# A change to a kernel

A Trainium2 kernel in raw Bass. Each change is traced through the code before it is run; then its result is given, and at the end why.

## The inputs

From the reference program:

~~~python
D_MODEL = 1024
BATCH = 1
SEQ = 256
DEPTH = 2
HEAD_DIM = 64
H_A = 4
H_B = 4
H_C = 8
D_MIX = (H_A + H_B + H_C) * HEAD_DIM
IDX_HEADS = 8
IDX_DIM = 64
TOPK_MAX = 256
DILATIONS = ((128, 1), (512, 4), (2048, 16))
Q_BLOCK = 128
D_FF = 2816
N_MOD = 9
IN_COLS = 3 * D_MIX + IDX_HEADS * IDX_DIM + IDX_DIM + IDX_HEADS
EPS = 1e-6
kernel_name = 'hybrid_dsa_stickbreak_dilated_macaron_adaln'
_drawn_inputs = setup_inputs
def setup_inputs(seed: int = 0) -> dict:
    key = jax.random.key(seed)
    ks = jax.random.split(key, 24)
    f32 = jnp.float32
    L, D = DEPTH, D_MODEL
    def nrm(k, shape, scale):
        return jax.random.normal(k, shape, f32) * scale
    def gain(k, shape):
        return 1.0 + 0.05 * jax.random.normal(k, shape, f32)
    return {
        'x': nrm(ks[0], (BATCH, SEQ, D), 1.0),
        'c': nrm(ks[1], (BATCH, D), 1.0),
        'w_ada': nrm(ks[2], (L, D, N_MOD * D), 0.5 * D ** -0.5),
        'b_ada': nrm(ks[3], (L, N_MOD * D), 0.02),
        'norm_ffn1': gain(ks[4], (L, D)),
        'w_gate1': nrm(ks[5], (L, D, D_FF), D ** -0.5),
        'w_up1': nrm(ks[6], (L, D, D_FF), D ** -0.5),
        'w_down1': nrm(ks[7], (L, D_FF, D), D_FF ** -0.5),
        'norm_mix': gain(ks[8], (L, D)),
        'w_in': nrm(ks[9], (L, D, IN_COLS), D ** -0.5),
        'qn_a': gain(ks[10], (L, HEAD_DIM)),
        'kn_a': gain(ks[11], (L, HEAD_DIM)),
        'qn_c': gain(ks[12], (L, HEAD_DIM)),
        'kn_c': gain(ks[13], (L, HEAD_DIM)),
        'g_out': gain(ks[14], (L, D_MIX)),
        'w_out': nrm(ks[15], (L, D_MIX, D), D_MIX ** -0.5),
        'norm_ffn2': gain(ks[16], (L, D)),
        'w_gate2': nrm(ks[17], (L, D, D_FF), D ** -0.5),
        'w_up2': nrm(ks[18], (L, D, D_FF), D ** -0.5),
        'w_down2': nrm(ks[19], (L, D_FF, D), D_FF ** -0.5),
    }
def setup_inputs(seed=0):
    import zlib
    import numpy as np
    out = dict(_drawn_inputs(seed))
    spreads = {}
    factors = {'norm_ffn1': 3.479,
     'qn_a': 6.543,
     'kn_a': 7.548,
     'qn_c': 5.5,
     'kn_c': 6.939,
     'norm_ffn2': 4.286}
    for name, (base, spread) in spreads.items():
        noise = np.random.default_rng([zlib.crc32(name.encode()), seed]).standard_normal(out[name].shape)
        drawn = base * np.exp(spread * noise) if base else spread * noise
        out[name] = jnp.asarray(drawn.astype(out[name].dtype))
    for name, factor in factors.items():
        out[name] = (out[name] * factor).astype(out[name].dtype)
    return out
~~~

## The kernel

This version passes the check below. Parts that the changes do not touch are left out, as marked.

~~~python
from contextlib import ExitStack
import numpy as np
import concourse.bass as bass
from concourse import mybir
F32 = mybir.dt.float32
F32R = mybir.dt.float32r
BF16 = mybir.dt.bfloat16
I32 = mybir.dt.int32
ALU = mybir.AluOpType
ACT = mybir.ActivationFunctionType
AX_X = mybir.AxisListType.X
P = 128
HD = 64
H_A, H_B, H_C, H_I = 4, 4, 8, 8
DILATIONS = ((128, 1), (512, 4), (2048, 16))
EPS = 1e-6
NEG = -1e30
TAKEN = -3e38
CW = 256
NSLOT = 3
N_MOD = 9
GRP = 4
def slopes():
    n = H_A + H_C
    every = np.exp2(np.float32(-8.0) * np.arange(1, n + 1, dtype=np.float32) / np.float32(n))
    return [float(s) for i, s in enumerate(every) if i % 3 == 2], [float(s) for i, s in enumerate(every) if i % 3 != 2]
def build(nc, x, c, w_ada, b_ada, norm_ffn1, w_gate1, w_up1, w_down1, norm_mix, w_in, qn_a, kn_a, qn_c, kn_c,
          g_out, w_out, norm_ffn2, w_gate2, w_up2, w_down2, out):
    _, S, D = x.shape
    L = w_in.shape[0]
    FF = w_gate1.shape[2]
    KT = D // P
    TT = S // P
    NF = FF // CW
    FT = FF // P
    HALF = 512
    TOPK = min(256, S // 4)
# ... lines 38 to 40 left out
    CHUNKS = [("qi", 0), ("qi", 1), ("ki", 0), ("kc", 0), ("qc", 0), ("vc", 0), ("kb", 0), ("qb", 0),
              ("kc", 1), ("qc", 1), ("ka", 0), ("qa", 0), ("vb", 0), ("vc", 1), ("va", 0)]
    NC = len(CHUNKS)
    NORMED = [n for n, (k, _) in enumerate(CHUNKS) if k in ("ka", "qa", "kc", "qc")]
    GAIN = {"qa": 0, "ka": 1, "qc": 2, "kc": 3}
    OUT_CHUNKS = [(0, 1), (1, 1), (2, 1), (3, 1), (4, 2), (6, 2)]
    U_FFN = (0, NF + NC // NSLOT + len(OUT_CHUNKS) // NSLOT)
    U_IN = NF
    U_OUT = NF + NC // NSLOT
    U_LAYER = U_FFN[1] + NF
    ADA_L = N_MOD * D // CW
    AHEAD = 2 * D // CW
    MID = ADA_L - 3 * NF
    CT = CW // P
    assert MID == 3 and KT * N_MOD == ADA_L * CT
    ADA_PRE = 2
    ADA_TURNS = (NF + 2 + NF, NF + 1)
# ... lines 58 to 62 left out
    out_v = out.rearrange("b (t p) d -> p (b t) d", p=P)
    ctx = ExitStack()
    with ctx:
        def sb(name, shape, dt=F32):
            return ctx.enter_context(nc.sbuf_tensor(name, shape, dt))
        def sem(name):
            return ctx.enter_context(nc.semaphore(name))
        raws = sb("raw", [P, NSLOT, 8 * CW])
        raw = [raws[:, k, :] for k in range(NSLOT)]
        whi = [sb(f"whi{k}", [P, 8 * CW], F32R) for k in range(NSLOT)]
        wlo = [sb(f"wlo{k}", [P, 8 * CW], F32R) for k in range(NSLOT)]
        ada = sb("ada", [P, 2, KT, CW])
        xs = sb("xs", [P, TT, D])
        xn = sb("xn", [P, TT, D])
        hTf = sb("hTf", [P, KT, S])
        hhi = sb("hhi", [P, KT, S], F32R)
        hlo = sb("hlo", [P, KT, S], F32R)
        gate = sb("gate", [P, D])
        room = sb("room", [P, 24, S])
        sqr = sb("sqr", [P, 2, S])
        rqk = sb("rqk", [P, 2, S])
        selb = sb("selb", [P, P + S])
        kiT = sb("kiT", [P, S])
        wi = sb("wi", [P, TT, H_I])
        aliA = sb("aliA", [P, H_A, S])
        aliC = sb("aliC", [P, H_C, S])
        causal = sb("causal", [P, S])
        strictT = sb("strictT", [P, S], BF16)
        ident = sb("ident", [P, P])
        ones = sb("ones", [P, P])
        heads1 = sb("heads1", [P, P])
        upper = sb("upper", [P, P])
        zero16 = sb("zero16", [P, P], BF16)
        LG = [sb(f"LG{k}", [P, 4 * S]) for k in range(2)]
        pT = sb("pT", [P, 3, GRP, P])
# ... lines 98 to 123 left out
        GATE_HELD = (0, 3 * D, 0)
        GATE_BIAS = (0, 1, 0)
        pre_ada = [ada[:, :, :, :]] + [raws[:, 0:2, :].rearrange("p a (k n) -> p a k n", k=KT), heads[:, :, :].rearrange("p (a k) n -> p a k n", a=2)] + [ada[:, :, :, :]]
        pre_acc = [acc[:, 0:2, :]] + [w.rearrange("p (a n) -> p a n", a=2) for w in (gate[:, 0:HALF], gate[:, HALF:D], eb[:, 0:HALF])]
        rows = vs[0:N_MOD + 4, :, :]
        score = acc
# ... lines 130 to 146 left out
        PS = [ctx.enter_context(nc.psum_tensor(f"bank{i}", [P, HALF], F32)) for i in range(8)]
        DB = PS[0:4]
        GB, UB0, UB1, SB_ = PS[4], PS[5], PS[6], PS[7]
        PROJ = [PS[0], PS[1], PS[7]]
        EVEN, ODD, SSB, TRB, PVB = PS[3], PS[4], PS[2], PS[5], PS[6]
        CUM = (PS[2], PS[0], PS[1])
# ... lines 153 to 182 left out
        silu_ready = sem("silu_ready")
        u_done = sem("u_done")
        gu_ready = sem("gu_ready")
        guhi_ready = sem("guhi_ready")
# ... lines 187 to 211 left out
        PAIRS = ["rel0", "rel1", "rel2", "C00", "C01", "Z0", "Z1", "C10", "C11", "A0", "A1"]
        SOFT = ["C00", "C01", "C10", "C11", "A0", "A1"]
        TRS = [(s, b) for s in SOFT for b in range(int(s[-1]) + 1)]
        PVS = ["C00", "C01", "C10", "B0", "C11", "B1", "A0", "A1"]
        PAIR_READS = PAIRS[3:]
        TPB = ((PS[4], PS[5]), (PS[6], PS[7]))
        GATES = ((PS[4], PS[5]), (PS[2], PS[3]), (PS[4], PS[5]))
        LATE = ("A1",)
        LOGITS = [LG[0], LG[1], zf[:, GRP * (S + P):KT * S], LG[0], LG[1], eb]
        TR_BANK = [PS[7] if tr in (("C11", 1), ("A1", 0)) else TRB for tr in TRS]
        PV_BANK = [PS[2] if job in ("B0", "B1", "A1") else PVB for job in PVS]
        def last_in_bank(banks, n):
            return max([m + 1 for m in range(n) if banks[m] is banks[n]], default=0)
        def in_pair(job):
            return (PS[0], PS[1]) if job in LATE else (EVEN, ODD)
        def width(job):
            return P * (int(job[-1]) + 1)
        def logits_of(job):
            return LOGITS[SOFT.index(job)][:, 0:GRP * width(job)].rearrange("p (h s) -> p h s", h=GRP)
        def chunk_cols(w, n=CW):
            return w[:, :].rearrange("p (k n) -> p k n", k=8)[:, :, 0:n]
        def at_cols(start, n):
            return slice(start, start + n) if isinstance(start, int) else bass.ds(start, n)
        def turn(l, n):
            return l * U_LAYER + n
        def copied(n):
            return sum(m not in NORMED for m in range(n + 1))
        def nth(l, per_layer, n):
            return l * per_layer + n
        def ada_turn(l, slot, n):
            return ADA_PRE + l * ADA_TURNS[slot] + n
        MODC_PRE = 1
        MODC_L = 4
        ACC_L = NF + MID + NF
        NB = 3
        GROUPS = [H_A * HD, H_B * HD, H_C * HD]
        NN = 4 * TT
        NORM_AT = {0: 0, 1: 1, 3: 2, 2: 3}
        @block.sync
        def _(sp):
            sp.dma_start(cT[:, :], c.rearrange("b (k p) -> p (b k)", p=P), allow_slow_non_contiguous=True).then_inc(c_in, 16)
            sp.dma_start(rows[0:N_MOD, :, :], b_ada.rearrange("l (m d) -> m l d", d=D)).then_inc(rows_in, 16)
            for n, g in enumerate((norm_ffn1, norm_mix, norm_ffn2, g_out)):
                sp.dma_start(rows[N_MOD + n:N_MOD + n + 1, :, :], g.rearrange("(a l) d -> a l d", a=1)).then_inc(rows_in, 16)
            for n, g in enumerate((qn_a, kn_a, qn_c, kn_c)):
                for half in range(2):
                    sp.dma_start(qkg[half * HD:half * HD + HD, :, n], g.rearrange("l p -> p l"),
                                 allow_slow_non_contiguous=True).then_inc(gains_in, 16)
            sp.wait_ge(ada_full[0], 16)
            sp.dma_start(xs[:, :, :], x_v).then_inc(x_in, 16)
            def fill(slot, use, dst, src, waited=False):
                if not waited:
                    sp.wait_ge(split_done[slot], use + 1)
                sp.dma_start(dst, src).then_inc(raw_full[slot], 16)
            def gate_up(use, k0, f0, wg, wu):
                fill(0, use, chunk_cols(raw[0]), wg[:, at_cols(k0, KT), at_cols(f0, CW)])
                fill(1, use, chunk_cols(raw[1]), wu[:, at_cols(k0, KT), at_cols(f0, CW)])
            def down(use, r0, wd):
                fill(2, use, raw[2][:, :].rearrange("p (k n) -> p k n", k=2), wd[:, bass.ds(r0, 2), :])
            def gate_bias(l, n):
                sp.dma_start(LG[GATE_BIAS[n]][:, :], b_ada[bass.ds(l, 1), (3 * n + 2) * D:(3 * n + 3) * D]
                             .rearrange("a d -> (a d)").partition_broadcast(P)).then_inc(bias_full[GATE_BIAS[n]], 16)
            def ffn(l, base, wg, wu, wd, *gates):
                with sp.Fori(0, NF - 1) as i:
                    use, k0, f0, r0 = (sp.snap(v) for v in (turn(l, base) + i, l * KT, i * CW + CW, l * FT + i * 2))
                    down(use, r0, wd)
                    gate_up(sp.snap(use + 1), k0, f0, wg, wu)
                for n in gates:
                    gate_bias(l, n)
                down(turn(l, base) + (NF - 1), sp.snap(l * FT + (NF - 1) * 2), wd)
            sp.wait_ge(acc_ready, 2)
            gate_up(0, 0, 0, v_gate, v_up)
            QA = CHUNKS.index(("qa", 0))
# ... lines 285 to 307 left out
            def fill(slot, turn_, row, col):
                pool.wait_ge(ada_used[slot], turn_)
                pool.dma_start(ada[:, slot, :, :], v_ada[:, row, col]).then_inc(ada_full[slot], 16)
# ... lines 311 to 334 left out
        def _(act):
            act.wait_ge(c_in, 16)
            act.activation(cT[:, :], cT[:, :], ACT.Silu).then_inc(silu_c, 1)
            def split_hi(slot, use, pieces=None):
                act.wait_ge(raw_full[slot], (use + 1) * 16)
                if pieces is None:
                    pieces = [(whi[slot][:, :], raw[slot][:, :])]
                for dst, src in pieces:
                    last = act.activation(dst, src, ACT.Copy)
                last.then_inc(hi_full[slot], 1)
            def root(t, counts):
                act.drain()
                for a, b in ((0, 1),) if len(counts) == 1 else ((0, 2), (2, 3)):
                    act.activation(rs[:, t, a:b], ss[:, t, a:b], ACT.Ln, scale=1.0 / counts[a], bias=eps[:, :])
                act.drain()
                act.activation(rs[:, t, 0:len(counts)], rs[:, t, 0:len(counts)], ACT.Exp, scale=-0.5).then_inc(rs_ready, 1)
            def boundary(l, n, x_done):
                for t in range(TT):
                    act.wait_ge(x_ready, x_done + t + 1)
                    act.activation(xn[:, t, :], xs[:, t, :], ACT.Square, accum_out=ss[:, t, 0:1])
                    root(t, [D])
                if n in (0, 2):
                    act.preload_act_table(ACT.Silu)
                high_of_h(l, n)
            def high_of_h(l, n):
                if n < 3:
                    act.wait_ge(mods_ready, nth(l, NB, n + 1))
                for t in range(TT):
# ... lines 363 to 370 left out
                    act.wait_ge(hTf_ready, nth(l, NN, NORM_AT[n] * TT + t + 1))
                    act.activation(hhi[:, :, t * P:(t + 1) * P], hTf[:, :, t * P:(t + 1) * P], ACT.Copy).then_inc(hhi_ready, 1)
            def ffn_step(l, which, i, ahead, after):
                base = turn(l, U_FFN[which])
                n = nth(l, 2 * NF, which * NF) + i
                act.wait_ge(g_done, n + 1)
                act.activation(silu, GB[:, :], ACT.Silu).then_inc(silu_ready, 1)
                split_hi(2, base + i)
                for ft in range(2):
                    act.wait_ge(gu_ready, n * 2 + ft + 1)
                    act.activation(guhi[:, ft * S:(ft + 1) * S], guf[:, ft * S:(ft + 1) * S], ACT.Copy).then_inc(guhi_ready, 1)
                    if ft == 0 or ahead:
                        split_hi(ft, after + i if ahead else after)
                if not ahead:
                    split_hi(1, after)
            def ffn(l, which, after):
                with act.Fori(0, NF - 1) as i:
                    ffn_step(l, which, i, True, turn(l, U_FFN[which] + 1))
                ffn_step(l, which, NF - 1, False, turn(l, after))
                act.preload_act_table_set("natural_log_exp_and_others")
            def mix_split(l, n):
                slot = n % NSLOT
                pieces = None
                if CHUNKS[n][0] == "ki":
                    r = chunk_cols(raw[slot])
                    w = chunk_cols(whi[slot])
                    pieces = [(w[:, :, 0:HD], r[:, :, 0:HD]), (w[:, :, HD:2 * HD], r[:, :, 0:HD]),
                              (w[:, :, P:P + H_I], r[:, :, HD:HD + H_I])]
                split_hi(slot, turn(l, U_IN + n // NSLOT), pieces)
            def evacuate(l, n):
# ... lines 401 to 403 left out
                if n in NORMED:
                    act.activation(sqr[:, :, :], bank[:, :].rearrange("p (a s) -> p a s", a=2), ACT.Square).then_inc(sq_ready, 1)
                    return
                both = bank[:, :].rearrange("p (a s) -> p a s", a=2)
# ... lines 408 to 418 left out
            def inv_rms(l, n):
                j = NORMED.index(n)
                act.wait_ge(ssq_done, nth(l, len(NORMED), j + 1))
                if j >= 1:
                    act.wait_ge(proj_dve, nth(l, len(NORMED), j))
                act.activation(rqk[:, :, :], SSB[:, :].rearrange("p (a s) -> p a s", a=2), ACT.Ln, scale=1.0 / HD, bias=eps[:, :])
                act.drain()
                act.activation(rqk[:, :, :], rqk[:, :, :], ACT.Exp, scale=-0.5).then_inc(rqk_ready, 1)
            def rel_relu(l, j):
                act.wait_ge(pair_done, nth(l, len(PAIRS), j + 1))
                if j >= 2:
                    act.wait_ge(rel_used, nth(l, 3, j - 1))
                for odd in range(2):
                    last = act.activation(LG[j % 2][:, odd * HALF:(odd + 1) * HALF], (EVEN, ODD)[odd][:, :], ACT.Relu)
                last.then_inc(rel_read, 1)
            def exps(l, job):
                j = SOFT.index(job)
                act.wait_ge(logits_ready, nth(l, len(SOFT), j + 1))
                lg = logits_of(job)
                for h in range(GRP):
                    last = act.activation(lg[:, h, :], lg[:, h, :], ACT.Exp, bias=mx[:, j, h:h + 1], accum_out=sm[:, j, h:h + 1])
                last.then_inc(exps_ready, 1)
            def copy_pT(l, job, *blocks):
                for b in blocks:
                    n = TRS.index((job, b))
                    act.wait_ge(tr_done, nth(l, len(TRS), n + 1))
                    act.activation(pT[:, n % 3, :, :], TR_BANK[n][:, :].rearrange("p (h t) -> p h t", h=GRP), ACT.Copy).then_inc(pT_ready, 1)
            def softplus_log(l, st):
                z, e = ((z0, e0), (z1, e1))[st]
                act.wait_ge(pair_read, nth(l, 8, PAIR_READS.index(f"Z{st}") + 1))
                act.activation(e, z, ACT.Abs)
                act.drain()
                act.activation(e, e, ACT.Exp, scale=-1.0)
                act.drain()
                act.activation(e, e, ACT.Ln, bias=1.0).then_inc(ln_ready, 1)
            def stick_exps(l):
                for j in range(3):
                    act.wait_ge(zc_ready, nth(l, 3, j + 1))
                    part = z1 if j == 2 else z0[:, 2 * j:2 * j + 2, :]
                    act.activation(part, part, ACT.Exp).then_inc(a_ready, 1)
# ... lines 459 to 519 left out
        def _(dve):
# ... lines 521 to 562 left out
            def late_tables():
                dve.wait_ge(cols_done, 1)
                dve.tensor_copy(cols[:, :, :, :], PS[0][:, 0:L * KT * 13].rearrange("p (l k m) -> p l k m", l=L, k=KT))
                dve.wait_ge(x_in, 16)
                dve.sem_inc(x_ready, TT)
                dve.wait_ge(gains_in, 8 * 16)
                dve.drain().then_inc(tables, 1)
            def weigh_rows(sums, chunks):
                for k in range(KT):
                    if k == 0:
                        dve.tensor_scalar(sums, chunks[:, :, k, :], cT[:, 0:1], None, ALU.mult)
                    else:
                        last = dve.scalar_tensor_tensor(sums, chunks[:, :, k, :], cT[:, k:k + 1], sums, ALU.mult, ALU.add)
                    if k < KT - 1:
                        dve.drain()
                last.then_inc(acc_ready, 1)
            def weigh_ada(turns, slots, sums):
                for slot, n in zip(slots, turns):
                    dve.wait_ge(ada_full[slot], n * 16)
                weigh_rows(sums, ada[:, slots[0]:slots[-1] + 1, :, :])
                for slot in slots:
                    dve.drain().then_inc(ada_used[slot], 1)
            def weigh_mid(l, m):
                sums = acc[:, m:m + 1, :] if m < 2 else held[:, 0:CW].rearrange("p (a n) -> p a n", a=1)
                weigh_ada([ada_turn(l, m % 2, NF + m // 2 + 1)], [m % 2], sums)
            def read_modc(done, dst, bank):
                dve.wait_ge(modc_done, done)
                return dve.tensor_copy(dst, bank)
            def open_gate(l, n):
                dve.wait_ge(bias_full[GATE_BIAS[n]], 16 * (l + 1 if n == 1 else nth(l, 2, n // 2 + 1)))
                dve.wait_ge(gate_done, nth(l, NB, n + 1))
                for half in range(2):
                    cut = slice(half * HALF, (half + 1) * HALF)
                    last = dve.tensor_tensor(gate[:, cut], GATES[n][half][:, :], LG[GATE_BIAS[n]][:, cut], ALU.add)
                last.then_inc(gate_read, 1)
            def split_lo(slot, use, pieces=None):
                dve.wait_ge(hi_full[slot], use + 1)
                if pieces is None:
                    pieces = [(wlo[slot][:, :], raw[slot][:, :], whi[slot][:, :])]
                for dst, src, hi in pieces:
                    last = dve.tensor_tensor(dst, src, hi.bitcast(F32), ALU.subtract)
                last.then_inc(split_done[slot], 1)
# ... lines 605 to 619 left out
            def transposed(l, n, gain, shift):
# ... lines 621 to 628 left out
                for t in range(TT):
                    dve.wait_ge(hhi_ready, nth(l, NN, NORM_AT[n] * TT + t + 1))
                    tok = slice(t * P, (t + 1) * P)
                    dve.tensor_tensor(hlo[:, :, tok], hTf[:, :, tok], hhi[:, :, tok].bitcast(F32), ALU.subtract).then_inc(h_ready, 1)
            def modulation(l, n, sums):
                dve.drain()
                if n == 1:
                    dve.wait_ge(modc_done, MODC_PRE + nth(l, MODC_L, 1))
                dve.tensor_tensor(modAB[:, :], sums, biasL[:, 3 * n:3 * n + 2, :].rearrange("p m k -> p (m k)"), ALU.add)
                dve.drain()
                dve.scalar_tensor_tensor(modA, modA, 1.0, colL[:, :, N_MOD + n], ALU.add, ALU.mult).then_inc(mods_ready, 1)
            def boundary(l, n):
                for t in range(TT):
                    refine(l, n, t, 1, [D])
                    if n == 1 and t == 0:
                        modulation(l, 1, PS[6][:, 0:2 * KT])
                transposed(l, n, modA, modB)
            def residual(l, n):
# ... lines 647 to 649 left out
                for t in range(TT):
# ... lines 651 to 657 left out
                    else:
                        dve.scalar_tensor_tensor(xs[:, t, :], xn[:, t, :], 0.5, xs[:, t, :], ALU.mult, ALU.add).then_inc(x_ready, 1)
            def ffn_step(l, which, i, ahead, after):
                base = turn(l, U_FFN[which])
                n = nth(l, 2 * NF, which * NF) + i
                if which == 0:
                    weigh_ada([ada_turn(l, k, i + 1) for k in range(2)], [0, 1],
                              held[:, at_cols(i * (2 * CW), 2 * CW)].rearrange("p (a n) -> p a n", a=2))
                else:
                    weigh_ada([ada_turn(l, 0, NF + 2 + i + 1)], [0], held[:, at_cols(i * CW + CW, CW)].rearrange("p (a n) -> p a n", a=1))
                dve.wait_ge(hi_full[2], base + i + 1)
                dve.tensor_tensor(wlo[2][:, 0:D], raw[2][:, 0:D], whi[2][:, 0:D].bitcast(F32), ALU.subtract)
                dve.wait_ge(silu_ready, n + 1)
                for ft in range(2):
                    cut = slice(ft * S, (ft + 1) * S)
                    dve.wait_ge(u_done, n * 2 + ft + 1)
                    dve.tensor_tensor(guf[:, cut], silu[:, cut], (UB0, UB1)[ft][:, 0:S], ALU.mult).then_inc(gu_ready, 1)
                    dve.wait_ge(guhi_ready, n * 2 + ft + 1)
                    dve.tensor_tensor(gulo[:, cut], guf[:, cut], guhi[:, cut].bitcast(F32), ALU.subtract).then_inc(gulo_ready, 1)
                    if ft == 0:
                        dve.tensor_tensor(wlo[2][:, D:2 * D], raw[2][:, D:2 * D], whi[2][:, D:2 * D].bitcast(F32), ALU.subtract).then_inc(split_done[2], 1)
                split_lo(0, after + i if ahead else after)
                if ahead:
                    split_lo(1, after + i)
            def ffn(l, which, after):
                with dve.Fori(0, NF - 1) as i:
                    ffn_step(l, which, i, True, turn(l, U_FFN[which] + 1))
                ffn_step(l, which, NF - 1, False, turn(l, after))
                residual(l, 2 * which)
            def mix_split(l, n):
                slot = n % NSLOT
                pieces = None
                if CHUNKS[n][0] == "ki":
                    r, w, v = chunk_cols(raw[slot]), chunk_cols(whi[slot]), chunk_cols(wlo[slot])
                    pieces = [(v[:, :, 0:HD], r[:, :, 0:HD], w[:, :, 0:HD]), (v[:, :, HD:2 * HD], r[:, :, 0:HD], w[:, :, HD:2 * HD]),
                              (v[:, :, P:P + H_I], r[:, :, HD:HD + H_I], w[:, :, P:P + H_I])]
                split_lo(slot, turn(l, U_IN + n // NSLOT), pieces)
            def head_norm(l, n):
                kind, part = CHUNKS[n]
                j = NORMED.index(n)
                dve.wait_ge(rqk_ready, nth(l, len(NORMED), j + 1))
                dst = {"qa": qk1[:, 0:2, :], "ka": qk1[:, 2:4, :], "qc": qcT[:, 2 * part:2 * part + 2, :],
                       "kc": kcT[:, 2 * part:2 * part + 2, :]}[kind]
                both = lambda a: a.rearrange("p (a s) -> p a s", a=2)
                dve.scalar_tensor_tensor(dst, both(PROJ[n % 3][:, :]), qkgL[:, GAIN[kind]:GAIN[kind] + 1], rqk[:, :, :],
                                         ALU.mult, ALU.mult).then_inc(proj_dve, 1)
# ... lines 704 to 722 left out
            def take_top(t, rounds):
                sc = score[:, t, 0:P * (t + 1)]
                for _ in range(rounds):
                    dve.max(top8[:, :], sc)
                    dve.drain()
                    dve.match_replace(sc, top8[:, :], sc, TAKEN)
                    dve.drain()
            def select(t):
                w = P * (t + 1)
                dve.tensor_scalar(selb[:, t * P:t * P + w], score[:, t, 0:w], TAKEN, NEG, ALU.not_equal, ALU.mult)
                dve.drain()
            def logits(l, job):
# ... lines 735 to 742 left out
                for odd_, bank in enumerate((even, odd)):
                    last = dve.scalar_tensor_tensor(lg[:, odd_::2, :], bank[:, 0:2 * w].rearrange("p (h s) -> p h s", h=2), HD ** -0.5,
                                                    bias[:, odd_::2, S - w:S], ALU.mult, ALU.add)
                last.then_inc(pair_read, 1)
                dve.drain()
                if job[0] == "A":
                    t = int(job[-1])
                    dve.tensor_tensor(lg, lg, selb[:, t * P:t * P + w].unsqueeze(1).to_broadcast([P, GRP, w]), ALU.add)
                    dve.drain()
                dve.tensor_reduce(mx[:, j, :], lg, AX_X, ALU.max)
                dve.drain()
                dve.tensor_scalar(mx[:, j, :], mx[:, j, :], -1.0, None, ALU.mult).then_inc(logits_ready, 1)
            def read_out(l, job):
# ... lines 756 to 767 left out
                else:
                    dve.tensor_tensor(dst.rearrange("p (h d) -> p h d", h=GRP), src.rearrange("p (h d) -> p h d", h=GRP),
                                      rsm[:, j, :].unsqueeze(2).to_broadcast([P, GRP, HD]), ALU.mult).then_inc(o_read, 1)
            def stick_logits(l, st):
                z = (z0, z1)[st]
                w = S - st * P
                dve.wait_ge(pair_done, nth(l, len(PAIRS), PAIRS.index(f"Z{st}") + 1))
                for odd_, bank in enumerate((EVEN, ODD)):
                    last = dve.scalar_tensor_tensor(z[:, odd_::2, :], bank[:, 0:2 * w].rearrange("p (h s) -> p h s", h=2), HD ** -0.5,
                                                    strictT[:, 0:w].unsqueeze(1).to_broadcast([P, 2, w]), ALU.mult, ALU.add)
                last.then_inc(pair_read, 1)
            def softplus(l, st):
                z, e = ((z0, e0), (z1, e1))[st]
                dve.wait_ge(ln_ready, nth(l, 2, st + 1))
                dve.scalar_tensor_tensor(e, z, 0.0, e, ALU.max, ALU.add).then_inc(log1m_ready, 1)
            def minus_cum(l):
                for j in range(3):
                    part = z1 if j == 2 else z0[:, 2 * j:2 * j + 2, :]
                    dve.wait_ge(cum_done, nth(l, 3, j + 1))
                    dve.tensor_tensor(part, part, CUM[j][:, :].rearrange("p (h s) -> p h s", h=4 if j == 2 else 2), ALU.subtract).then_inc(zc_ready, 1)
# ... lines 788 to 797 left out
            dve.drain()
            with dve.Fori(0, L) as l:
                dve.tensor_copy(colL[:, :, :], cols[:, bass.ds(l, 1), :, :].rearrange("p a k m -> p (a k) m"))
                dve.tensor_copy(biasL[:, :, :], cols[:, bass.ds(l, 1), :, 0:N_MOD].rearrange("p a k m -> p m (a k)"))
# ... lines 802 to 808 left out
                for n in range(NC + 1):
# ... lines 810 to 813 left out
                    if n == 0:
                        open_gate(l, 1)
                        off = 6 * KT
                        read_modc(MODC_PRE + nth(l, MODC_L, 2), modc[:, off:off + 12], PS[1][:, 0:12]).then_inc(modc_read, 1)
                    if n in (1, 2):
                        weigh_mid(l, n - 1)
# ... lines 820 to 882 left out
                ffn(l, 1, U_LAYER)
                read_modc(MODC_PRE + nth(l, MODC_L, 4), modc[:, N_MOD * KT:(N_MOD + 2) * KT], PS[6][:, 0:2 * KT])
        @block.tensor
        def _(pe):
            pe.wait_ge(tables, 1)
            pe.wait_ge(rows_in, 5 * 16)
            for l in range(L):
                for k in range(KT):
                    o = (l * KT + k) * 13
                    last = pe.transpose(PS[0][:, o:o + 13], rows[:, l, k * P:(k + 1) * P], ident[0:13, 0:13])
            last.then_inc(cols_done, 1)
            def three(ps, l_hi, l_lo, r_hi, r_lo, first, last):
                pe.matmul(ps, l_hi, r_hi, start=first, stop=False)
                pe.matmul(ps, l_hi, r_lo, start=False, stop=False)
                return pe.matmul(ps, l_lo, r_hi, start=False, stop=last)
            def sum_ada(ready, slots, bank, at_=0, sums=acc):
                pe.wait_ge(acc_ready, ready)
                for slot in slots:
                    for j in range(CT):
                        last = pe.matmul(bank[:, at_:at_ + 1], sums[:, slot, j * P:(j + 1) * P], ones[:, 0:1], start=True, stop=True)
                        at_ += 1
                return last
            def sum_held(ready, at_, count, bank):
                pe.wait_ge(acc_ready, ready)
                for j in range(count):
                    last = pe.matmul(bank[:, j:j + 1], held[:, at_ + j * P:at_ + (j + 1) * P], ones[:, 0:1], start=True, stop=True)
                last.then_inc(modc_done, 1)
            def spread_gate(l, n, *halves):
                pe.wait_ge(acc_ready, nth(l, ACC_L, AHEAD // 2 + (2, NF, NF + MID + 3)[n]))
                for half in halves:
                    at_ = GATE_HELD[n] + half * HALF
                    last = pe.matmul(GATES[n][half][:, :], ones[:, :], held[:, at_:at_ + HALF], start=True, stop=True)
                if halves[-1] == 1:
                    last.then_inc(gate_done, 1)
            def turn_h(l, n):
                for t in range(TT):
                    for half in range(2):
                        pe.wait_ge(xn_ready, nth(l, 2 * NN, (NORM_AT[n] * TT + t) * 2 + half + 1))
                        for k in range(4):
                            kk = half * 4 + k
                            last = pe.transpose(TPB[t][half][:, k * P:(k + 1) * P], xn[:, t, kk * P:(kk + 1) * P], ident[:, :])
                        last.then_inc(tp_done, 1)
            def wait_high(l, n, t=TT - 1):
                pe.wait_ge(hhi_ready, nth(l, NN, NORM_AT[n] * TT + t + 1))
            def wait_low(l, n, t=TT - 1):
                pe.wait_ge(h_ready, nth(l, NN, NORM_AT[n] * TT + t + 1))
            def by_high(l, n, ps, wh, wl):
                for k in range(KT):
                    pe.matmul(ps, wh[:, k, :], hhi[:, k, :], start=k == 0, stop=False)
                    pe.matmul(ps, wl[:, k, :], hhi[:, k, :], start=False, stop=False)
                wait_low(l, n)
                for k in range(KT):
                    last = pe.matmul(ps, wh[:, k, :], hlo[:, k, :], start=False, stop=k == KT - 1)
                return last
            def ffn_step(l, which, i, is_last):
                use = turn(l, U_FFN[which]) + i
                n = nth(l, 2 * NF, which * NF) + i
                pe.wait_ge(split_done[0], use + 2)
                wh, wl = chunk_cols(whi[0]), chunk_cols(wlo[0])
                for ft in range(2):
                    last = by_high(l, 2 * which, GB[:, ft * S:(ft + 1) * S], wh[:, :, ft * P:(ft + 1) * P], wl[:, :, ft * P:(ft + 1) * P])
                last.then_inc(g_done, 1)
                pe.wait_ge(split_done[1], use + 2)
                wh, wl = chunk_cols(whi[1]), chunk_cols(wlo[1])
                for ft in range(2):
                    for k in range(KT):
                        last = three((UB0, UB1)[ft][:, 0:S], wh[:, k, ft * P:(ft + 1) * P], wl[:, k, ft * P:(ft + 1) * P],
                                     hhi[:, k, :], hlo[:, k, :], k == 0, k == KT - 1)
                    last.then_inc(u_done, 1)
                if is_last:
                    pe.wait_ge(silu_ready, n + 1)
                    spread_gate(l, 2 * which, 0)
                def down(ft, t, close):
                    tok = slice(ft * S + t * P, ft * S + (t + 1) * P)
                    for half in range(2):
                        w = slice(ft * D + half * HALF, ft * D + (half + 1) * HALF)
                        last = three(DB[2 * t + half][:, :], guhi[:, tok], gulo[:, tok], whi[2][:, w], wlo[2][:, w], False, close)
                    return last
                pe.wait_ge(gulo_ready, n * 2 + 1)
                if is_last:
                    spread_gate(l, 2 * which, 1)
                    down(0, 0, False)
                else:
                    for t in range(TT):
                        down(0, t, False)
                pe.wait_ge(split_done[2], use + 2)
                pe.wait_ge(gulo_ready, n * 2 + 2)
                if is_last:
                    down(1, 0, True).then_inc(d_done, 1)
                    down(0, 1, False)
                    down(1, 1, True).then_inc(d_done, 1)
                else:
                    for t in range(TT):
                        down(1, t, False)
            def ffn(l, which):
                for b in range(4):
                    if b == 3:
                        wait_high(l, 2 * which)
                    pe.matmul(DB[b][:, :], zero16[:, :], zero16[:, :].unsqueeze(1).to_broadcast([P, HALF // P, P]), start=True, stop=False)
                with pe.Fori(0, NF - 1) as i:
                    ffn_step(l, which, i, False)
                ffn_step(l, which, NF - 1, True)
            def project(l, n):
                kind, part = CHUNKS[n]
                slot = n % NSLOT
                bank = PROJ[n % 3]
                pe.wait_ge(split_done[slot], turn(l, U_IN + n // NSLOT) + 2)
                if n >= 3:
                    if n - 3 in NORMED:
                        pe.wait_ge(proj_dve, nth(l, len(NORMED), NORMED.index(n - 3) + 1))
                    else:
                        pe.wait_ge(proj_act, nth(l, NC - len(NORMED), copied(n - 3)))
                elif n == 1:
                    pe.wait_ge(modc_read, l + 1)
                wh, wl = chunk_cols(whi[slot]), chunk_cols(wlo[slot])
                if kind[0] == "v":
                    for t in range(TT):
                        tok = slice(t * P, (t + 1) * P)
                        for k in range(KT):
                            last = three(bank[:, t * CW:(t + 1) * CW], hhi[:, k, tok], hlo[:, k, tok], wh[:, k, :], wl[:, k, :], k == 0, k == KT - 1)
                else:
                    for ct in range(1 if kind == "ki" else 2):
                        if n == 0:
                            last = by_high(l, 1, bank[:, ct * S:(ct + 1) * S], wh[:, :, ct * P:(ct + 1) * P], wl[:, :, ct * P:(ct + 1) * P])
                            continue
                        for k in range(KT):
                            cut = slice(ct * P, (ct + 1) * P)
                            last = three(bank[:, ct * S:(ct + 1) * S], wh[:, k, cut], wl[:, k, cut], hhi[:, k, :], hlo[:, k, :], k == 0, k == KT - 1)
                    if kind == "ki":
                        for t in range(TT):
                            tok = slice(t * P, (t + 1) * P)
                            for k in range(KT):
                                last = three(bank[:, S + t * H_I:S + (t + 1) * H_I], hhi[:, k, tok], hlo[:, k, tok],
                                             wh[:, k, P:P + H_I], wl[:, k, P:P + H_I], k == 0, k == KT - 1)
                last.then_inc(proj_done, 1)
            def sum_squares(l, n):
                j = NORMED.index(n)
                pe.wait_ge(sq_ready, nth(l, len(NORMED), j + 1))
                if j >= 1:
                    pe.wait_ge(rqk_ready, nth(l, len(NORMED), j))
                pe.matmul(SSB[:, :].rearrange("p (a s) -> p a s", a=2), heads1[:, :], sqr[:, :, :], start=True, stop=True).then_inc(ssq_done, 1)
            def pair(l, job, products):
                j = PAIRS.index(job)
# ... lines 1026 to 1032 left out
                for n, (head, lhsT, rhs, w) in enumerate(products):
                    bank = in_pair(job)[head % 2]
                    last = pe.matmul(bank[:, (n // 2) * w:(n // 2 + 1) * w], lhsT, rhs, start=True, stop=True)
                last.then_inc(pair_done, 1)
            def head_rows(h):
                return slice((h % 2) * HD, (h % 2 + 1) * HD)
            def relevance(l, j):
                if j == 0:
                    pe.wait_ge(proj_act, nth(l, NC - len(NORMED), 3))
                t = 0 if j == 0 else 1
                tok = slice(t * P, (t + 1) * P)
                heads = {0: range(8), 1: range(4), 2: range(4, 8)}[j]
                w = P * (t + 1)
                pair(l, f"rel{j}", [(h, qk1[head_rows(h), h // 2, tok], kiT[head_rows(h), 0:w], w) for h in heads])
            def attend(l, job):
                t = int(job[-1])
                tok = slice(t * P, (t + 1) * P)
                w = width(job)
                if t == 0:
                    pe.wait_ge(proj_dve, nth(l, len(NORMED), {"C00": 2, "C10": 4, "A0": 6}[job]))
                if job[0] == "A":
                    q, k = qk1[:, 0:2, :], qk1[:, 2:4, :]
                else:
                    g = int(job[1])
                    q, k = qcT[:, 2 * g:2 * g + 2, :], kcT[:, 2 * g:2 * g + 2, :]
                pair(l, job, [(h, q[head_rows(h), h // 2, tok], k[head_rows(h), h // 2, 0:w], w) for h in range(GRP)])
            def stick(l, st):
                if st == 0:
                    pe.wait_ge(proj_act, nth(l, NC - len(NORMED), copied(7)))
                pair(l, f"Z{st}", [(h, kbT[head_rows(h), h // 2, st * P:(st + 1) * P], qbT[head_rows(h), h // 2, st * P:S], S - st * P)
                                   for h in range(GRP)])
            def cumulate(l):
                pe.wait_ge(log1m_ready, nth(l, 2, 2))
                pe.wait_ge(rqk_ready, nth(l, len(NORMED), len(NORMED)))
                pe.wait_ge(proj_act, nth(l, NC - len(NORMED), copied(NC - 2)))
                for j in range(2):
                    hs = slice(2 * j, 2 * j + 2)
                    both = CUM[j][:, :].rearrange("p (h s) -> p h s", h=2)
                    pe.matmul(both, upper[:, :], e0[:, hs, :], start=True, stop=False)
                    pe.matmul(both[:, :, P:S], ones[:, :], e1[:, hs, :], start=False, stop=True).then_inc(cum_done, 1)
                pe.matmul(CUM[2][:, :].rearrange("p (h s) -> p h s", h=4), upper[:, :], e1, start=True, stop=True).then_inc(cum_done, 1)
            def turn_probs(l, job, *blocks):
                j = SOFT.index(job)
                lg = logits_of(job)
                pe.wait_ge(exps_ready, nth(l, len(SOFT), j + 1))
                for b in blocks:
                    n = TRS.index((job, b))
                    if last_in_bank(TR_BANK, n):
                        pe.wait_ge(pT_ready, nth(l, len(TRS), last_in_bank(TR_BANK, n)))
                    elif n:
                        pe.wait_ge(proj_act, nth(l, NC - len(NORMED), NC - len(NORMED)))
                    for h in range(GRP):
                        last = pe.transpose(TR_BANK[n][:, h * P:(h + 1) * P], lg[:, h, b * P:(b + 1) * P], ident[:, :])
                    last.then_inc(tr_done, 1)
            def values(l, job):
                t = int(job[-1])
                n = PVS.index(job)
                if job[0] == "B":
                    pe.wait_ge(a_ready, nth(l, 3, 3))
                    off = H_A * HD
                    probs = lambda b, h: z1[:, h, :] if b == 1 else z0[:, h, t * P:(t + 1) * P]
                else:
                    pe.wait_ge(pT_ready, nth(l, len(TRS), TRS.index((job, t)) + 1))
                    off = 0 if job[0] == "A" else (H_A + H_B) * HD + int(job[1]) * GRP * HD
                    probs = lambda b, h: pT[:, TRS.index((job, b)) % 3, h, :]
                if last_in_bank(PV_BANK, n):
                    pe.wait_ge(o_read, nth(l, len(PVS), last_in_bank(PV_BANK, n)))
                for h in range(GRP):
                    for b in range(t + 1):
                        last = pe.matmul(PV_BANK[n][:, h * HD:(h + 1) * HD], probs(b, h), vs[:, b, off + h * HD:off + (h + 1) * HD],
                                         start=(b == 0), stop=(b == t))
                last.then_inc(pv_done, 1)
# ... lines 1105 to 1107 left out
            with pe.Fori(0, L) as l:
                turn_h(l, 0)
                ffn(l, 0)
                sum_held(nth(l, ACC_L, AHEAD // 2 + 6), D, 2 * KT, PS[6])
                turn_h(l, 1)
                spread_gate(l, 1, 0, 1)
                sum_held(nth(l, ACC_L, AHEAD // 2 + NF), 4 * D, 12, PS[1])
                wait_high(l, 1)
                for n in range(NC):
# ... lines 1117 to 1141 left out
                    if n == 13:
                        turn_probs(l, "C10", 0)
                        attend(l, "A0")
                        cumulate(l)
                values(l, "C10")
                attend(l, "A1")
                turn_probs(l, "C11", 0, 1)
                values(l, "B0")
                values(l, "C11")
                turn_probs(l, "A0", 0)
                values(l, "B1")
                values(l, "A0")
                turn_probs(l, "A1", 0, 1)
                values(l, "A1")
                turn_h(l, 3)
                for n, (k0, nk) in enumerate(OUT_CHUNKS):
                    slot = n % NSLOT
                    pe.wait_ge(split_done[slot], turn(l, U_OUT + n // NSLOT) + 2)
                    if n == 0:
                        for low in (False, True):
                            for t in range(TT):
                                (wait_low if low else wait_high)(l, 3, t)
                                tok = slice(t * P, (t + 1) * P)
                                for half in range(2):
                                    w = slice(half * HALF, (half + 1) * HALF)
                                    if low:
                                        last = pe.matmul(DB[2 * t + half][:, :], hlo[:, 0, tok], whi[slot][:, w], start=False, stop=False)
                                    else:
                                        pe.matmul(DB[2 * t + half][:, :], hhi[:, 0, tok], whi[slot][:, w], start=True, stop=False)
                                        pe.matmul(DB[2 * t + half][:, :], hhi[:, 0, tok], wlo[slot][:, w], start=False, stop=False)
                        last.then_inc(out_done, 1)
                        continue
                    for t in range(TT):
                        for k in range(nk):
                            kt = k0 + k
                            tok = slice(t * P, (t + 1) * P)
                            for half in range(2):
                                w = slice(k * D + half * HALF, k * D + (half + 1) * HALF)
                                last = three(DB[2 * t + half][:, :], hhi[:, kt, tok], hlo[:, kt, tok], whi[slot][:, w], wlo[slot][:, w],
                                             False, kt == KT - 1)
                        if n == len(OUT_CHUNKS) - 1:
                            last.then_inc(d_done, 1)
# ... lines 1184 to 1186 left out
                ffn(l, 1)
                sum_held(nth(l, ACC_L, AHEAD // 2 + NF + MID + NF), D, 2 * KT, PS[6])
_INS = ['x', 'c', 'w_ada', 'b_ada', 'norm_ffn1', 'w_gate1', 'w_up1', 'w_down1', 'norm_mix', 'w_in', 'qn_a', 'kn_a',
        'qn_c', 'kn_c', 'g_out', 'w_out', 'norm_ffn2', 'w_gate2', 'w_up2', 'w_down2']
def kernel(**inputs):
    import numpy as _np
    import concourse.bacc as _bacc
    from concourse import mybir as _mybir
    from concourse.bass_utils import run_bass_kernel_spmd as _run
    nc = _bacc.Bacc("TRN2", target_bir_lowering=False, num_devices=1)
    arrays, args = {}, []
    for name in _INS:
        a = _np.ascontiguousarray(inputs[name])
        arrays[f"in_{name}_dram"] = a
        args.append(nc.dram_tensor(f"in_{name}_dram", a.shape, _mybir.dt.from_np(a.dtype), kind="ExternalInput").ap())
    shape = inputs["x"].shape
    args.append(nc.dram_tensor("out_0_dram", shape, _mybir.dt.float32, kind="ExternalOutput").ap())
    build(nc, *args)
    r = _run(nc, [arrays], core_ids=[0])
    return r.results[0]["out_0_dram"]
~~~

## The check

Each version is built for the chip and then run in the instruction-level simulator with its race detector on. The run must end, and the outputs must be finite and agree with the reference within bounds. A version can fail by a data race, a semaphore race, a deadlock, NaN or inf, wrong values, a read of memory that it has not written, or a refusal by the build. The simulator fills memory that was never written with NaN and refuses most reads of bytes that still belong to an earlier tile.

## Change 1, to the kernel above

~~~diff
--- before.py
+++ after.py
@@ -75,8 +75,8 @@
         xs = sb("xs", [P, TT, D])
         xn = sb("xn", [P, TT, D])
         hTf = sb("hTf", [P, KT, S])
-        hhi = sb("hhi", [P, KT, S], F32R)
-        hlo = sb("hlo", [P, KT, S], F32R)
+        both_h = sb("both_h", [P, KT, 2, S], F32R)
+        hhi, hlo = both_h[:, :, 0, :], both_h[:, :, 1, :]
         gate = sb("gate", [P, D])
         room = sb("room", [P, 24, S])
         sqr = sb("sqr", [P, 2, S])
@@ -895,6 +895,12 @@
                 pe.matmul(ps, l_hi, r_hi, start=first, stop=False)
                 pe.matmul(ps, l_hi, r_lo, start=False, stop=False)
                 return pe.matmul(ps, l_lo, r_hi, start=False, stop=last)
+            def by_both(ps, wh, wl):
+                twice = ps.unsqueeze(1).to_broadcast([P, 2, S])
+                for k in range(KT):
+                    pe.matmul(ps, wl[:, k, :], hhi[:, k, :], start=k == 0, stop=False)
+                    last = pe.matmul(twice, wh[:, k, :], both_h[:, k, :, :], start=False, stop=k == KT - 1)
+                return last
             def sum_ada(ready, slots, bank, at_=0, sums=acc):
                 pe.wait_ge(acc_ready, ready)
                 for slot in slots:
@@ -934,21 +940,23 @@
                 for k in range(KT):
                     last = pe.matmul(ps, wh[:, k, :], hlo[:, k, :], start=False, stop=k == KT - 1)
                 return last
-            def ffn_step(l, which, i, is_last):
+            def ffn_step(l, which, i, is_last, is_first=False):
                 use = turn(l, U_FFN[which]) + i
                 n = nth(l, 2 * NF, which * NF) + i
                 pe.wait_ge(split_done[0], use + 2)
                 wh, wl = chunk_cols(whi[0]), chunk_cols(wlo[0])
                 for ft in range(2):
-                    last = by_high(l, 2 * which, GB[:, ft * S:(ft + 1) * S], wh[:, :, ft * P:(ft + 1) * P], wl[:, :, ft * P:(ft + 1) * P])
+                    cut = slice(ft * P, (ft + 1) * P)
+                    if is_first:
+                        last = by_high(l, 2 * which, GB[:, ft * S:(ft + 1) * S], wh[:, :, cut], wl[:, :, cut])
+                    else:
+                        last = by_both(GB[:, ft * S:(ft + 1) * S], wh[:, :, cut], wl[:, :, cut])
                 last.then_inc(g_done, 1)
                 pe.wait_ge(split_done[1], use + 2)
                 wh, wl = chunk_cols(whi[1]), chunk_cols(wlo[1])
                 for ft in range(2):
-                    for k in range(KT):
-                        last = three((UB0, UB1)[ft][:, 0:S], wh[:, k, ft * P:(ft + 1) * P], wl[:, k, ft * P:(ft + 1) * P],
-                                     hhi[:, k, :], hlo[:, k, :], k == 0, k == KT - 1)
-                    last.then_inc(u_done, 1)
+                    cut = slice(ft * P, (ft + 1) * P)
+                    by_both((UB0, UB1)[ft][:, 0:S], wh[:, :, cut], wl[:, :, cut]).then_inc(u_done, 1)
                 if is_last:
                     pe.wait_ge(silu_ready, n + 1)
                     spread_gate(l, 2 * which, 0)
@@ -979,7 +987,8 @@
                     if b == 3:
                         wait_high(l, 2 * which)
                     pe.matmul(DB[b][:, :], zero16[:, :], zero16[:, :].unsqueeze(1).to_broadcast([P, HALF // P, P]), start=True, stop=False)
-                with pe.Fori(0, NF - 1) as i:
+                ffn_step(l, which, 0, False, True)
+                with pe.Fori(1, NF - 1) as i:
                     ffn_step(l, which, i, False)
                 ffn_step(l, which, NF - 1, True)
             def project(l, n):
@@ -1005,9 +1014,8 @@
                         if n == 0:
                             last = by_high(l, 1, bank[:, ct * S:(ct + 1) * S], wh[:, :, ct * P:(ct + 1) * P], wl[:, :, ct * P:(ct + 1) * P])
                             continue
-                        for k in range(KT):
-                            cut = slice(ct * P, (ct + 1) * P)
-                            last = three(bank[:, ct * S:(ct + 1) * S], wh[:, k, cut], wl[:, k, cut], hhi[:, k, :], hlo[:, k, :], k == 0, k == KT - 1)
+                        cut = slice(ct * P, (ct + 1) * P)
+                        last = by_both(bank[:, ct * S:(ct + 1) * S], wh[:, :, cut], wl[:, :, cut])
                     if kind == "ki":
                         for t in range(TT):
                             tok = slice(t * P, (t + 1) * P)
~~~

### Trace

1. The hunks, in order.
- Hunk 1: `hhi` and `hlo` become views `both_h[:, :, 0, :]` and `both_h[:, :, 1, :]` of one F32R tensor [128, 8, 2, 256].
- Hunk 2: new `by_both`: per k, `wl·hhi` into `ps`, then `wh·both_h[:, k, :, :]` into `twice`, a view of `ps` of shape [128, 2, 256] with step 0.
- Hunk 3: `ffn_step` gains `is_first`; the gate (GB = PS[4]) uses `by_high` only then; the up product (PS[5], PS[6]) always uses `by_both`. Touches `g_done`, `u_done`, and the `h_ready` wait inside `by_high`.
- Hunk 4: trip 0 is peeled out of `pe.Fori`, which now runs 1..9.
- Hunk 5: `project`, n ≥ 1 and kinds not starting with v, uses `by_both` on PROJ banks.

2. Space and layout. The old pair took 2 × 8 × 256 × 4 = 16384 bytes per partition; `both_h` takes the same 16384. In elements, `hhi[:, k, :]` covers k·512 .. k·512+255 and `hlo[:, k, :]` covers k·512+256 .. k·512+511. Are the later steps still inside a row? The row is 4096 elements and the largest step is 512, so no step crosses partitions.

3. Writers of the views. ScalarE: `act.activation(hhi[:, :, t * P:(t + 1) * P], hTf[...], ACT.Copy).then_inc(hhi_ready, 1)`. VectorE: `dve.wait_ge(hhi_ready, ...)`, then writes `hlo[:, :, tok]` and reads `hhi[:, :, tok].bitcast(F32)`. Does sharing one tensor create an overlap? For t = 0 VectorE writes k·512+256..383; ScalarE for t = 1 writes k·512+128..255 and may run at the same time. The byte sets interleave but are disjoint. TensorE's `by_high` reads all of `hhi` while VectorE writes `hlo`, again disjoint bytes. Both halves, t = 0 and 1, are written under these names, so all of `both_h` is filled once `h_ready` reaches the norm's final count. Parts of `high_of_h` and `transposed` are left out.

4. Counts after peeling. NF = 2816 / 256 = 11. Old trips: Fori 0..9 and then 10. New trips: 0, Fori 1..9, then 10, still eleven. For l = 0, which = 0, `use` = i and `n` = i. Trip 0 waits `split_done[0] ≥ 2`, gives `g_done` = 1 and `u_done` = 1, 2. Trip 5 waits ≥ 7, gives `g_done` = 6 and `u_done` = 11, 12; VectorE waits `n * 2 + ft + 1` = 11, 12. Trip 10 waits ≥ 12, gives `g_done` = 11, `u_done` = 21, 22. Every increment sits on the last matmul of its group, so the totals other engines expect are unchanged.

5. The wait that leaves with `by_high`. `wait_low(l, n)` ran twice on every trip; now only on trip 0. Is `hlo` read before it is written? In `ffn`, `wait_high(l, 2 * which)` precedes the fourth zeroing matmul. Trip 0, ft = 0, calls `by_high`, which waits `h_ready ≥ nth(l, 8, NORM_AT[n]·2 + 2)`: 2 for l = 0, which = 0; 8 for which = 1 (NORM_AT[2] = 3); 10 and 16 for l = 1. Every `by_both` of that ffn comes later in TensorE's stream, including the trip-0 up product. The target does not depend on i, so the dropped waits were already met. In `project`, n = 0 keeps `by_high(l, 1, ...)` with target 4 for l = 0, ahead of n ≥ 1. The removed `three` loops carried no waits.

6. Later overwrites of `both_h`. The last `by_both` reads lie at the program points of the old reads, before the down matmuls that raise `d_done` and before `proj_done`. The Trainium skill, "TensorE: Matmul & The Clock Gate", states that matmuls start and end in program order, so those increments cover the earlier reads too.

7. Groups sharing a bank. In GB, ft = 0 fills columns 0..255 and finishes; ft = 1 opens with `start=k == 0` on columns 256..511. That start clears the bank's bits but keeps data, and ft = 0 receives no further matmul. In `project` the ct groups follow the same sequence; for "ki" the group at 0..255 closes before the `three` groups at `S + t * H_I` begin. No two groups are open together in one bank.

8. The repeated output `twice`. The moving operand `both_h[:, k, :, :]` is [128, 2, 256], contiguous, 512 columns, at the stated maximum of 128×512. The output pattern has 512 entries over 256 addresses inside one bank. Is the second visit an add? The Trainium skill, "PSUM — Partial Sum Buffer", states that a matmul without the first flag adds element by element where the written bit is set. The order in `by_both` matters here: at k = 0 the plain matmul `pe.matmul(ps, wl..., hhi..., start=k == 0)` clears the bank, writes 256 columns and sets their bits. The `twice` matmul always has `start=False`, so columns 0..255 of the stream add wh·hhi and columns 256..511 add wh·hlo onto the same addresses, 256 columns later. After k = 7 each element holds the sum of wl·hhi + wh·hhi + wh·hlo, the three terms of `three`, in a different fp32 order only.

9. The limits of step 8. That rule describes the bit per element. On whether a matmul output may carry a step of 0, the Trainium skill does not say; its warning about a destination named twice concerns DMAs, and no DMA changes here. The operand itself meets the stated conditions: PSUM, fp32, start partition 0, one bank, unit step innermost, 512 output columns. If the repeated addresses were instead written once, the last visit winning, the large term wh·hhi would be lost and the values would be far off. The printed flags give accumulation under the element rule.

10. Operand types. `wl`, `wh` and `both_h` are all F32R, stationary [128, 128], contraction 128. For "ki", `cut` = 0..127 covers the two HD-wide pieces written by `mix_split` in both `whi` and `wlo`, so no unwritten column is read. The bank waits at the head of `project` (`proj_dve`, `proj_act`, `modc_read`) stay ahead of the first matmul.

11. Weighing. Semaphore totals match, the single remaining `wait_low` per ffn precedes all reads of the low half, and no new shared bytes are unordered. No fault is certain from the printed lines. Two remain possible, both at `twice`: a refusal of the step-0 output at build, which would be met first, and wrong values if the repeat did not accumulate. The riskiest access is `pe.matmul(twice, wh[:, k, :], both_h[:, k, :, :], start=False, ...)`, closed by the preceding `pe.matmul(ps, wl[:, k, :], hhi[:, k, :], start=k == 0, ...)`, which sets the bits, and by `wait_low` in the peeled trip. The forecast is a pass, with real doubt left on that operand.

Verdict before the run: it passes the check (chance of passing: 62 in 100).

### Result

The version was refused by the build.

~~~text
AssertionError: Matmult output 0 (bank5): the access pattern [[512, 128], [0, 2], [1, 256]] ([step, count] pairs, steps in elements) names some elements more than once. No semaphore wait can go between two writes of one instruction, and bass does not define which of them stays (an accumulating DMA loses additions). Name each element once, or split the instruction into several, each waiting for the one before to complete.
  line 1118, in _: ffn(l, 0)
  line 990, in ffn: ffn_step(l, which, 0, False, True)
  line 959, in ffn_step: by_both((UB0, UB1)[ft][:, 0:S], wh[:, :, cut], wl[:, :, cut]).then_inc(u_done, 1)
  line 902, in by_both: last = pe.matmul(twice, wh[:, k, :], both_h[:, k, :, :], start=False, stop=k == KT - 1)
~~~

## Why change 1 failed

Another version passed the same check. Against the failing version (the hunks that bear on the fault; 4 others are left out):

~~~diff
--- before.py
+++ after.py
@@ -895,12 +895,6 @@
                 pe.matmul(ps, l_hi, r_hi, start=first, stop=False)
                 pe.matmul(ps, l_hi, r_lo, start=False, stop=False)
                 return pe.matmul(ps, l_lo, r_hi, start=False, stop=last)
-            def by_both(ps, wh, wl):
-                twice = ps.unsqueeze(1).to_broadcast([P, 2, S])
-                for k in range(KT):
-                    pe.matmul(ps, wl[:, k, :], hhi[:, k, :], start=k == 0, stop=False)
-                    last = pe.matmul(twice, wh[:, k, :], both_h[:, k, :, :], start=False, stop=k == KT - 1)
-                return last
             def sum_ada(ready, slots, bank, at_=0, sums=acc):
                 pe.wait_ge(acc_ready, ready)
                 for slot in slots:
@@ -940,23 +939,21 @@
                 for k in range(KT):
                     last = pe.matmul(ps, wh[:, k, :], hlo[:, k, :], start=False, stop=k == KT - 1)
                 return last
-            def ffn_step(l, which, i, is_last, is_first=False):
+            def ffn_step(l, which, i, is_last):
                 use = turn(l, U_FFN[which]) + i
                 n = nth(l, 2 * NF, which * NF) + i
                 pe.wait_ge(split_done[0], use + 2)
                 wh, wl = chunk_cols(whi[0]), chunk_cols(wlo[0])
                 for ft in range(2):
-                    cut = slice(ft * P, (ft + 1) * P)
-                    if is_first:
-                        last = by_high(l, 2 * which, GB[:, ft * S:(ft + 1) * S], wh[:, :, cut], wl[:, :, cut])
-                    else:
-                        last = by_both(GB[:, ft * S:(ft + 1) * S], wh[:, :, cut], wl[:, :, cut])
+                    last = by_high(l, 2 * which, GB[:, ft * S:(ft + 1) * S], wh[:, :, ft * P:(ft + 1) * P], wl[:, :, ft * P:(ft + 1) * P])
                 last.then_inc(g_done, 1)
                 pe.wait_ge(split_done[1], use + 2)
                 wh, wl = chunk_cols(whi[1]), chunk_cols(wlo[1])
                 for ft in range(2):
-                    cut = slice(ft * P, (ft + 1) * P)
-                    by_both((UB0, UB1)[ft][:, 0:S], wh[:, :, cut], wl[:, :, cut]).then_inc(u_done, 1)
+                    for k in range(KT):
+                        last = three((UB0, UB1)[ft][:, 0:S], wh[:, k, ft * P:(ft + 1) * P], wl[:, k, ft * P:(ft + 1) * P],
+                                     hhi[:, k, :], hlo[:, k, :], k == 0, k == KT - 1)
+                    last.then_inc(u_done, 1)
                 if is_last:
                     pe.wait_ge(silu_ready, n + 1)
                     spread_gate(l, 2 * which, 0)
@@ -1014,8 +1011,9 @@
                         if n == 0:
                             last = by_high(l, 1, bank[:, ct * S:(ct + 1) * S], wh[:, :, ct * P:(ct + 1) * P], wl[:, :, ct * P:(ct + 1) * P])
                             continue
-                        cut = slice(ct * P, (ct + 1) * P)
-                        last = by_both(bank[:, ct * S:(ct + 1) * S], wh[:, :, cut], wl[:, :, cut])
+                        for k in range(KT):
+                            cut = slice(ct * P, (ct + 1) * P)
+                            last = three(bank[:, ct * S:(ct + 1) * S], wh[:, k, cut], wl[:, k, cut], hhi[:, k, :], hlo[:, k, :], k == 0, k == KT - 1)
                     if kind == "ki":
                         for t in range(TT):
                             tok = slice(t * P, (t + 1) * P)
~~~

The cause is the output operand in `by_both`: `twice = ps.unsqueeze(1).to_broadcast([P, 2, S])`, passed as the destination of `pe.matmul(twice, wh[:, k, :], both_h[:, k, :, :], ...)`. The broadcast gives the pattern [[512, 128], [0, 2], [1, 256]]: 128 partitions, a step of 0 with count 2, then 256 columns. That is 512 writes per partition onto 256 elements, so one instruction names each element twice.

The deciding rule comes from the message: an instruction's output must name each element once, because bass does not define which write stays. The Trainium skill, "DMA: Bandwidth & Descriptors", states that rule for DMA destinations.

The message names bank5 because the peeled trip `ffn_step(l, which, 0, False, True)` sends the gate through `by_high`. The first `by_both` built is therefore the up product at ft = 0, k = 0, into `UB0` = PS[5].

The passing version deletes `by_both` and returns its calls to `by_high` and `three` in `ffn_step`, and to `three` in `project`. There wh·hhi and wh·hlo are separate matmuls, each naming its 256 columns once. This cures the fault by giving up the fusion. The `to_broadcast` on `zero16` in the original kernel is accepted because it repeats an input, while `DB[b][:, :]` is named once.

On a chip. The build refuses this version, so no program exists and nothing reaches a chip.

The trace in hindsight. Step 8 found the operand ("512 entries over 256 addresses") and then assumed that the written-bit rule covers two visits within one instruction. That was not checked. Step 9 admitted "the Trainium skill does not say", set the DMA rule aside, and still declared "The operand itself meets the stated conditions", which closes on the absence of a rule. Step 11 called the access "closed by the preceding" `start=k == 0` matmul. That is false: setting bits does nothing for the legality of the pattern. Step 11 also spoke of "the single remaining `wait_low` per ffn"; the peeled trip calls `by_high` for ft = 0 and ft = 1, so two such waits remain, with the same target, and the slip has no bearing on the refusal.

The printed code showed the risk. `to_broadcast` makes a step of 0 on a destination, while every printed broadcast in the passing kernel (`zero16`, `strictT`, `selb`, `rsm`, and the `partition_broadcast` of `b_ada`) is an input. With that, the refusal that step 11 ranked first should have been the forecast.

The counts in steps 2, 4 and 5 recount correctly. The second doubt, wrong values from the repeat, was not run, and the passing version has no such operand.

To carry over. When a change fuses two accumulating matmuls by broadcasting the PSUM output, write out the output's [step, count] pairs and compare the number of writes with the number of distinct elements. A step of 0 with a count above 1 is refused by the build on a matmul output, even with `start=False` after a matmul that set the bits, although it is accepted here on the moving operand (`zero16`).
